# Causal and window mask of the late attention steps moved from a VectorE multiply after the exponential into the PSUM accumulation of the scores

A Trainium2 kernel in raw Bass for eight cores, reviewed for correctness before it was run.

## The reference

~~~python
import jax, jax.numpy as jnp
from jax import lax
import numpy as np
D_MODEL = 1024
BATCH = 4
SEQ = 4096
DEPTH = 1
HEAD_DIM = 64
HEADS_PER_GROUP = D_MODEL // 128
ATT_GROUPS = ((128, 1), (512, 4), (2048, 16))
N_ATT_GROUPS = len(ATT_GROUPS)
N_ATT_HEADS = N_ATT_GROUPS * HEADS_PER_GROUP
ATT_WIDTH = N_ATT_HEADS * HEAD_DIM
ATT_OUT_WIDTH = HEADS_PER_GROUP * HEAD_DIM
ROT_DIM = HEAD_DIM // 4
ROPE_THETA = 500000.0
Q_BLOCK = 128
POOL_WINDOWS = (2, 4, 8, 16)
POOL_GROUPS = len(POOL_WINDOWS)
POOL_GROUP_WIDTH = D_MODEL // 8
POOL_WIDTH = POOL_GROUPS * POOL_GROUP_WIDTH
IN_WIDTH = 3 * ATT_WIDTH + POOL_WIDTH + 2 * D_MODEL
D_FF = -(-8 * D_MODEL // (3 * 256)) * 256
NORM_EPS = 1e-6
kernel_name = "hybrid_dilated_attn_pool_gated_block"
def rms_norm(x, g):
    xf = x.astype(jnp.float32)
    y = xf * lax.rsqrt(jnp.mean(xf * xf, axis=-1, keepdims=True) + NORM_EPS)
    return (y * g.astype(jnp.float32)).astype(x.dtype)
def partial_rope(x, pos):
    half = ROT_DIM // 2
    inv_freq = ROPE_THETA ** (-jnp.arange(0, ROT_DIM, 2, dtype=jnp.float32) / ROT_DIM)
    ang = pos.astype(jnp.float32)[:, None] * inv_freq[None, :]
    cos = jnp.cos(ang)[None, :, None, :]
    sin = jnp.sin(ang)[None, :, None, :]
    xr = x[..., :ROT_DIM].astype(jnp.float32)
    x1, x2 = xr[..., :half], xr[..., half:]
    rot = jnp.concatenate([x1 * cos - x2 * sin, x2 * cos + x1 * sin], axis=-1)
    return jnp.concatenate([rot.astype(x.dtype), x[..., ROT_DIM:]], axis=-1)
def dilated_attention(q, k, v):
    B, S = q.shape[0], q.shape[1]
    n_blocks = S // Q_BLOCK
    scale = HEAD_DIM ** -0.5
    k_pad = [jnp.pad(k[:, :, g], ((0, 0), (w, 0), (0, 0), (0, 0))) for g, (w, _) in enumerate(ATT_GROUPS)]
    v_pad = [jnp.pad(v[:, :, g], ((0, 0), (w, 0), (0, 0), (0, 0))) for g, (w, _) in enumerate(ATT_GROUPS)]
    q_blocks = q.reshape(B, n_blocks, Q_BLOCK, N_ATT_GROUPS, HEADS_PER_GROUP, HEAD_DIM).transpose(1, 0, 2, 3, 4, 5)
    def block_fn(args):
        n, q_blk = args
        start = n * Q_BLOCK
        qi = jnp.arange(Q_BLOCK)
        outs, lses = [], []
        for g, (w, d) in enumerate(ATT_GROUPS):
            n_keys = w // d + 1
            offs = d * jnp.arange(n_keys)
            idx = qi[:, None] + w - offs[None, :]
            band_k = lax.dynamic_slice_in_dim(k_pad[g], start, Q_BLOCK + w, axis=1)
            band_v = lax.dynamic_slice_in_dim(v_pad[g], start, Q_BLOCK + w, axis=1)
            kg = band_k[:, idx]
            vg = band_v[:, idx]
            valid = ((start + qi)[:, None] - offs[None, :]) >= 0
            s = jnp.einsum('bqhd,bqkhd->bhqk', q_blk[:, :, g], kg,
                           preferred_element_type=jnp.float32) * scale
            s = jnp.where(valid, s, -jnp.inf)
            m = jnp.max(s, axis=-1, keepdims=True)
            p = jnp.exp(s - m)
            l = jnp.sum(p, axis=-1, keepdims=True)
            o = jnp.einsum('bhqk,bqkhd->bhqd', p, vg.astype(jnp.float32)) / l
            outs.append(o)
            lses.append((m + jnp.log(l))[..., 0])
        alpha = jax.nn.softmax(jnp.stack(lses, axis=0), axis=0)
        o = jnp.sum(alpha[..., None] * jnp.stack(outs, axis=0), axis=0)
        return o.transpose(0, 2, 1, 3).astype(q_blk.dtype)
    out = lax.map(block_fn, (jnp.arange(n_blocks), q_blocks))
    return out.transpose(1, 0, 2, 3, 4).reshape(B, S, ATT_OUT_WIDTH)
def multiscale_pool(z):
    B, S = z.shape[0], z.shape[1]
    zf = z.astype(jnp.float32).reshape(B, S, POOL_GROUPS, POOL_GROUP_WIDTH)
    csum = jnp.concatenate([jnp.zeros_like(zf[:, :1]), jnp.cumsum(zf, axis=1)], axis=1)
    outs = []
    for g, w in enumerate(POOL_WINDOWS):
        cg = csum[:, :, g]
        lower = jnp.concatenate([jnp.zeros_like(cg[:, :w - 1]), cg[:, :S + 1 - w]], axis=1)
        count = jnp.minimum(jnp.arange(1, S + 1), w).astype(jnp.float32)
        outs.append((cg[:, 1:] - lower) / count[None, :, None] - zf[:, :, g])
    return jnp.stack(outs, axis=2)
def setup_inputs(seed: int = 0) -> dict:
    key = jax.random.key(seed)
    ks = jax.random.split(key, 16)
    f32 = jnp.float32
    def dense(k, shape, fan_in):
        return jax.random.normal(k, shape, f32) * (fan_in ** -0.5)
    def gain(k, shape):
        return jnp.ones(shape, f32) + 0.02 * jax.random.normal(k, shape, f32)
    return {
        "x": jax.random.normal(ks[0], (BATCH, SEQ, D_MODEL), f32),
        "norm_mix": gain(ks[1], (DEPTH, D_MODEL)),
        "w_in": dense(ks[2], (DEPTH, D_MODEL, IN_WIDTH), D_MODEL),
        "w_pool_group": dense(ks[3], (DEPTH, POOL_GROUPS, POOL_GROUP_WIDTH, POOL_GROUP_WIDTH), POOL_GROUP_WIDTH),
        "pool_scale": gain(ks[4], (DEPTH, POOL_WIDTH)),
        "w_att_branch": dense(ks[5], (DEPTH, ATT_OUT_WIDTH, D_MODEL), ATT_OUT_WIDTH),
        "w_pool_branch": dense(ks[6], (DEPTH, POOL_WIDTH, D_MODEL), POOL_WIDTH),
        "w_out": dense(ks[7], (DEPTH, D_MODEL, D_MODEL), D_MODEL),
        "norm_ffn": gain(ks[8], (DEPTH, D_MODEL)),
        "w_ffn_gate": dense(ks[9], (DEPTH, D_MODEL, D_FF), D_MODEL),
        "w_ffn_up": dense(ks[10], (DEPTH, D_MODEL, D_FF), D_MODEL),
        "w_ffn_down": dense(ks[11], (DEPTH, D_FF, D_MODEL), D_FF),
        "norm_final": gain(ks[12], (D_MODEL,)),
    }
def reference(x, norm_mix, w_in, w_pool_group, pool_scale, w_att_branch, w_pool_branch,
              w_out, norm_ffn, w_ffn_gate, w_ffn_up, w_ffn_down, norm_final):
    B, S, _ = x.shape
    pos = jnp.arange(S)
    h = x
    for l in range(DEPTH):
        u = rms_norm(h, norm_mix[l])
        proj = u @ w_in[l]
        q, k, v, z, g_att, g_pool = jnp.split(
            proj, np.cumsum([ATT_WIDTH, ATT_WIDTH, ATT_WIDTH, POOL_WIDTH, D_MODEL]).tolist(), axis=-1)
        q = partial_rope(q.reshape(B, S, N_ATT_HEADS, HEAD_DIM), pos)
        k = partial_rope(k.reshape(B, S, N_ATT_HEADS, HEAD_DIM), pos)
        grp = (B, S, N_ATT_GROUPS, HEADS_PER_GROUP, HEAD_DIM)
        att = dilated_attention(q.reshape(grp), k.reshape(grp), v.reshape(grp))
        pooled = multiscale_pool(z)
        pooled = jnp.einsum('bsgc,gce->bsge', pooled, w_pool_group[l].astype(jnp.float32))
        pooled = (pooled.reshape(B, S, POOL_WIDTH) * pool_scale[l].astype(jnp.float32)).astype(h.dtype)
        y_att = att @ w_att_branch[l]
        y_pool = pooled @ w_pool_branch[l]
        merged = jax.nn.sigmoid(g_att) * y_att + jax.nn.sigmoid(g_pool) * y_pool
        h = h + merged @ w_out[l]
        f = rms_norm(h, norm_ffn[l])
        h = h + (jax.nn.silu(f @ w_ffn_gate[l]) * (f @ w_ffn_up[l])) @ w_ffn_down[l]
    return rms_norm(h, norm_final)
~~~

## The kernel before

This version passed the check below.

Parts that the change does not touch are left out, as marked.

~~~python
import numpy as np
import concourse.bass as bass
import concourse.mybir as mybir
from concourse.bass_utils import run_bass_kernel_spmd
from contextlib import ExitStack
F32 = mybir.dt.float32
BF16 = mybir.dt.bfloat16
ALU = mybir.AluOpType
AF = mybir.ActivationFunctionType
D = 1024
S = 4096
NT = 2048
DFF = 2816
NJ = 22
EPS = 1e-6
GROUPS = ((128, 1), (512, 4), (2048, 16))
NBLK = (17, 20, 32)
BASE = 16512
UT_H, UT_O, ATT = 0, 8192, 16384
CST, MSK, ONE = 20480, 20608, 21120
A0 = 21248
QK_OFF = (A0, A0 + 3744, A0 + 7968)
V_OFF = (A0 + 2112, A0 + 6048, A0 + 11040)
ACC = A0 + 14112
WP = A0 + 18208
PT = A0 + 21280
RP, RPS, RT1, RT2 = A0 + 22816, A0 + 23584, A0 + 24352, A0 + 24736
TABO = A0 + 25120
NTMP = A0 + 28864
WP2 = A0 + 29888
POOLT = (WP2, A0 + 2048, A0 + 1024, A0)
MERGED, HT4, HT5 = A0 + 3744, A0 + 11936, A0 + 18208
SIG, M12, RING = ACC, ACC + 2048, (TABO, TABO + 2208)
WO = (A0 + 3072, A0 + 24352, A0 + 26656, A0 + 28864, A0 + 29376, A0 + 30912, A0 + 31424, MSK)
ACTT, RS2 = 8192, 19456
FT, SQ2 = ACC, A0
WGU = (TABO, A0 + 3744, A0 + 5792)
WD = (A0 + 7840, A0 + 28192)
SIL = A0 + 10656
OST = (A0 + 27168, A0 + 27680, A0 + 2048, A0 + 2560)
LQK = (4224, 4608, 6144)
TOFF = (0, 2112, 4416)
PIECES = ((2048, 512), (2560, 512), (3072, 512), (1536, 512), (3584, 512), (1024, 512), (512, 512), (0, 512))
# ... lines 44 to 50 left out
class Prog:
    ENGS = ("pe", "act", "dve", "pool", "sp")
    CE = ("pe", "act", "dve")
    def __init__(self, nc, es):
        self.nc, self.es = nc, es
        self.ops = {e: [] for e in self.ENGS}
        self.esem = {e: es.enter_context(nc.semaphore("es_" + e)) for e in self.CE}
# ... lines 58 to 61 left out
    def dsem(self):
        self.nsem += 1
        return DSem(self.es.enter_context(self.nc.semaphore(f"ds{self.nsem}")))
# ... lines 65 to 80 left out
    def dma(self, q, out, in_, ds, after=()):
        waits = self._waits(q, after)
        ds.cnt += 16
        self.ops[q].append((waits, lambda e: e.dma_start(out=out, in_=in_), (ds.sem, 16)))
        t = Tok(ds.sem, ds.cnt)
        self.dma_out.append(t)
# ... lines 87 to 100 left out
    def emit(self):
        with self.nc.Block() as block:
            for e, deco in (("pe", block.tensor), ("act", block.scalar), ("dve", block.vector),
                            ("pool", block.gpsimd), ("sp", block.sync)):
                ops = self.ops[e]
                def body(eng, ops=ops):
                    for waits, fn, inc in ops:
                        for s, v in waits:
                            eng.wait_ge(s, v)
                        if fn is not None:
                            ins = fn(eng)
                            if inc is not None:
                                ins.then_inc(inc[0], inc[1])
                deco(body)
# ... lines 115 to 131 left out
def build_program():
    nc = bass.Bass("TRN2", target_bir_lowering=False)
    dr = lambda n, s, k="ExternalInput": nc.dram_tensor(n, list(s), F32, kind=k).ap()
    T = dict(
# ... lines 136 to 139 left out
        rin=nc.dram_tensor("rin", [2, 32 * 6144], BF16, kind="Internal").ap(),
        rout=nc.dram_tensor("rout", [2, 32 * 6144], BF16, kind="Internal").ap())
    with ExitStack() as es:
        P = Prog(nc, es)
# ... lines 144 to 146 left out
def _body(nc, es, P, T):
    x, w_in, tab, cst, msk, wpg, wab, wpb, wout, wgu, wd, oT, rin, rout = [
        T[k] for k in ("x", "w_in", "tab", "cst", "msk", "wpg", "wab", "wpb", "wout", "wgu", "wd", "oT", "rin", "rout")]
    nview = [0]
    def at(name, off, n, dt):
        return nc.alloc_sbuf_tensor_at(name, [128, n], dt, offset=BASE + 4 * off)[:, :]
    ps_s = es.enter_context(nc.psum_tensor("ps_s", [128, 1024], F32))
    ps_o = es.enter_context(nc.psum_tensor("ps_o", [128, 1024], F32))
    ps_p = es.enter_context(nc.psum_tensor("ps_p", [128, 2048], F32))
    PSB = [ps_s[:, 0:512], ps_s[:, 512:1024], ps_o[:, 0:512], ps_o[:, 512:1024]] + \
          [ps_p[:, 512 * i:512 * i + 512] for i in range(4)]
    def f32(name, off, n):
        nview[0] += 1
        return at(f"{name}{nview[0]}", off, n, F32)
    def bf(name, off, n):
        nview[0] += 1
        return at(f"{name}{nview[0]}", off, n, BF16)
    def mm(out, lhsT, rhs, start, stop, after=()):
        return P.op("pe", lambda e: e.matmul(out, lhsT=lhsT, rhs=rhs, start=start, stop=stop), after)
    def mmx(out, lhsT, rhs, start, stop, after=()):
        return P.op("pe", lambda e: e.matmul(out, lhsT=lhsT, rhs=rhs, start=start, stop=stop,
                                             skip_group_check=True), after)
    def act(out, in_, func, after=(), **kw):
        return P.op("act", lambda e: e.activation(out=out, in_=in_, func=func, **kw), after)
    def tt(out, in0, in1, op, after=()):
        return P.op("dve", lambda e: e.tensor_tensor(out=out, in0=in0, in1=in1, op=op), after)
    def stt(out, in0, scalar, in1, op0, op1, after=()):
        return P.op("dve", lambda e: e.scalar_tensor_tensor(out=out, in0=in0, scalar=scalar, in1=in1,
                                                            op0=op0, op1=op1), after)
    uth = at("uth", UT_H, 16384, BF16).rearrange("p (c t) -> p c t", c=8)
    uto = at("uto", UT_O, 16384, BF16).rearrange("p (c t) -> p c t", c=8)
    att = at("att", ATT, 8192, BF16).rearrange("p (c t) -> p c t", c=4)
    cstv = at("cst_s", CST, 128, F32)
    mskv = at("msk_s", MSK, 1024, BF16)
    onev = at("one_s", ONE, 128, BF16)
    tabv = at("tab_s", TABO, 7488, BF16)
    wpv = [at(f"wp{i}", o, 3072, BF16).rearrange("p (c n) -> p c n", c=8) for i, o in enumerate((WP, WP + 1536, WP2))]
    t_cst = P.dma("sp", cstv, cst, P.dsem())
    t_one = P.op("dve", lambda e: e.memset(onev, 1.0 / D))
    def tile_of(w, o, c, n):
        return w[:, o:o + c * n].rearrange("p (c n) -> p c n", c=c)
# ... lines 188 to 195 left out
    def take_bank():
        k = nbank[0] % banks[0]
        nbank[0] += 1
        return k, PSB[4 + k]
    xbuf = [at("xs0", ATT, 4096, F32), at("xs1", ACC, 4096, F32), at("xs2", QK_OFF[2], 4096, F32)]
    rsv = [at(f"rs{j}", NTMP + 512 * j, 512, F32) for j in range(2)]
    d_x = [P.dsem() for _ in PIECES]
    d_xh = [[P.dsem(), P.dsem()] for _ in range(2)]
# ... lines 204 to 223 left out
    def squares(i, c0=0, c1=8):
        ts = []
        for c in range(c0, c1):
            o, p = u_of(i)[:, c, :], piece[i][:, c, :]
            ts.append(tt(o, p, p, ALU.mult, after=[t_ld[i][c // 4]]) if (i == 1 and c in (1, 3)) or (i == 2 and c % 2) else
                      act(o, p, AF.Square, after=[t_ld[i][c // 4]]))
        return ts
    def half_squares(h):
        u = [uto[:, c, 256 * h:256 * h + 256] for c in range(8)]
        return [tt(u[c], piece0[h][:, c, :], piece0[h][:, c, :], ALU.mult, after=[t_ld[0][h]]) if c % 2 else
                act(u[c], piece0[h][:, c, :], AF.Square, after=[t_ld[0][h]]) for c in range(8)]
    def half_piece(h, ts):
        u = [uto[:, c, 256 * h:256 * h + 256] for c in range(8)]
        k, ps = take_bank()
        t = None
        for c in range(8):
            t = mm(ps[:, 0:256], onev, u[c], c == 0, c == 7, after=[ts[c], t_one, bank_free[k]])
        r = rsv[0][:, 256 * h:256 * h + 256]
        bank_free[k] = act(r, ps[:, 0:256], AF.Ln, after=[t, t_cst], scale=1.0, bias=cstv[:, 96:97])
        t = act(r, r, AF.Exp, after=[bank_free[k]], scale=-0.5)
        for c in range(8):
            t_uh[h][c] = t_uc[0][c] = t_u[0] = stt(u[c], piece0[h][:, c, :], cstv[:, c:c + 1], r, ALU.mult, ALU.mult,
                                                   after=[t])
    def normalize(i, ts):
        n = PIECES[i][1]
        k, ps = take_bank()
        t = None
        for c in range(8):
            t = mm(ps[:, 0:n], onev, u_of(i)[:, c, :], c == 0, c == 7, after=[ts[c], t_one, bank_free[k]])
        r = rsv[i % 2][:, 0:n]
        t_ln = act(r, ps[:, 0:n], AF.Ln, after=[t, t_cst, t_u[i - 2] if i > 1 else None], scale=1.0,
                   bias=cstv[:, 96:97])
        bank_free[k] = t_ln
        t = act(r, r, AF.Exp, after=[t_ln], scale=-0.5)
        for c in range(8):
            t_uc[i][c] = t_u[i] = stt(u_of(i)[:, c, :], piece[i][:, c, :], cstv[:, c:c + 1], r, ALU.mult, ALU.mult,
                                      after=[t])
    qk = [at(f"qk{g}", QK_OFF[g], LQK[g], BF16) for g in range(3)]
    vs = [at(f"v{g}", V_OFF[g], NBLK[g] * 192, BF16).rearrange("p (b k) -> p b k", k=192) for g in range(3)]
    acc2 = at("acc", ACC, 4096, F32).rearrange("p (e t) -> p e t", e=2)
    acc = [acc2[:, e, :] for e in range(2)]
    pts = [at(f"pt{i}", PT + 512 * i, 1024, BF16) for i in range(3)]
    rp, rps = at("rp", RP, 1536, BF16), at("rps", RPS, 1536, BF16)
    rt1, rt2 = at("rt1", RT1, 384, F32), at("rt2", RT2, 384, F32)
    ntm = [at(f"ntm{i}", NTMP + 512 * i, 512, F32) for i in range(2)]
    t_ones = [None] * 3
    def ones_of(g, after=()):
        t_ones[g] = P.op("dve", lambda e: e.memset(vs[g][:, :, 64:128], 1.0), after)
    slot_free = [None] * 3
    t_v = [None] * 12
    t_rope = [None] * 12
    def qk_item(u, wcol, src, col, n, dst, d, i_src=None):
        def emit():
            k, ps = take_bank()
            t = None
            for c in range(8):
                t = mm(ps[:, 0:n], wpv[u % 3][:, c, wcol:wcol + 128], src[:, c, col:col + n], c == 0, c == 7,
                       after=[t_wp[u], bank_free[k], i_src[c] if i_src else None])
            bank_free[k] = act(dst, by_residue(ps[:, 0:n], d), AF.Copy, after=[t, slot_free[u % 3]])
        return emit
    def v_item(u, batch, i_src=None, on_act=False):
        g = u % 3
        d = GROUPS[g][1]
        def emit():
            k, ps = take_bank()
            t = None
            for i, (b, src, s0) in enumerate(batch):
                for c in range(8):
                    t = mm(ps[:, i * 128:(i + 1) * 128], src[:, c, s0:s0 + 127 * d + 1:d], wpv[u % 3][:, c, 256:384],
                           c == 0, c == 7, after=[t_wp[u], bank_free[k], i_src[c] if i_src else None])
            nb, b0 = len(batch), batch[0][0]
            by = batch[1][0] - b0 if nb > 1 else 1
            outv = vs[g][:, b0:b0 + by * (nb - 1) + 1:by, :].rearrange("p b (h k) -> p b h k", k=64)[:, :, 0:3:2, :]
            inv = ps[:, 0:nb * 128].rearrange("p (b h k) -> p b h k", b=nb, h=2)
            if u < 2 and not on_act:
                t_v[u] = bank_free[k] = P.op("dve", lambda e: e.tensor_copy(out=outv, in_=inv), [t, slot_free[g]])
            else:
                t_v[u] = bank_free[k] = act(outv, inv, AF.Copy, after=[t, slot_free[g]])
# ... lines 302 to 308 left out
    def rope_gather(u):
# ... lines 310 to 315 left out
        for e in range(2):
            t = P.dma("sp", rows[16 * e:16 * e + 16, :], qk[g][64 * e:64 * e + 16, :], d_r[0], after=[t_q])
        t2 = P.dma("sp", rp[:, 0:n // 4], fine, d_r[1], after=[t, rope_free[0]])
        for e in range(2):
# ... lines 320 to 324 left out
    def rope_turn(u, t_in):
# ... lines 326 to 329 left out
        def stretch(j):
            c = slice(j * h, j * h + h)
            tc = tabv[:, TOFF[g] + j * h:TOFF[g] + j * h + h]
            tsn = tabv[:, TOFF[g] + n // 4 + j * h:TOFF[g] + n // 4 + j * h + h]
            t1 = tt(rt1[:, 0:h], rp[:, c], tc, ALU.mult, after=[t_in, t_tab[g], st[0]])
            t2 = tt(rt2[:, 0:h], rps[:, c], tsn, ALU.mult, after=[st[0]])
            st[0] = tt(rp[:, c], rt1[:, 0:h], rt2[:, 0:h], ALU.add, after=[t1, t2])
            if j == 3:
                s = rout[u % 2, 0:32 * n]
                ts = P.dma("pool", s.rearrange("(p x) -> p x", x=n // 4), rp[:, 0:n // 4], d_r[2], after=[st[0]])
                rows = s.rearrange("(q x) -> q x", x=n)
                for e in range(2):
                    t_rope[u] = P.dma("pool", qk[g][64 * e:64 * e + 16, :], rows[16 * e:16 * e + 16, :], d_r[3], after=[ts])
                rope_free[0] = ts
        for j in range(4):
            turns.append((n_item[0] + TURN + j, stretch, j))
    def v_blocks(g):
        d = GROUPS[g][1]
        blocks = []
        for b in range(16):
            r, qb = divmod(b, 16 // d)
            blocks.append((b, uto, r + 128 * d * qb))
        for r in range(d):
            blocks.append((16 + r, uth, 2048 - 128 * d + r))
        return blocks
    def own_item(u, typ, m, i_src=None):
        g = u % 3
        d = GROUPS[g][1]
        return qk_item(u, 128 * typ, uto, 512 * m, 512, own_dst(qk[g][:, 2048 * typ:2048 * typ + 2048], d, m), d, i_src)
    def halo_item(u, m=0, i_src=None):
        g = u % 3
        d = GROUPS[g][1]
        h = 128 * d
        if g == 2:
            return qk_item(u, 128, uth, 512 * m, 512, own_dst(qk[g][:, 4096:6144], d, m), d, i_src)
        return qk_item(u, 128, uth, 2048 - h, h, by_residue_dst(qk[g][:, 4096:4096 + h], d), d, i_src)
    def unit_items(u):
        g = u % 3
        items = [own_item(u, typ, m) for typ in range(2) for m in range(4)]
        items += [halo_item(u, m) for m in range(4 if g == 2 else 1)]
        nqk = len(items)
        blocks = v_blocks(g)
        items += [v_item(u, blocks[b0:b0 + 4]) for b0 in range(0, len(blocks), 4)]
        return items, nqk
    s_free = [[None], [None]]
    pt_free = [None] * 3
    o_free = [None, None]
    acc_t = [None, None]
    att_done = [None] * 4
    norm_q = []
    nstep = [0]
    pend = []
    nt_free = [None, None]
    def step_blocks(g, s):
        if g == 1:
            r, q0 = s // 2, 2 * (s % 2)
            return [(4 * r + q, 4 * r + q - 1 if q else 16 + r) for q in (q0, q0 + 1)]
        if g == 0:
            return [(b, b - 1 if b else 16) for b in (2 * s, 2 * s + 1)]
        return [(b, 16 + b) for b in (2 * s, 2 * s + 1)]
    def mask_of(g, s):
        o = 0 if g == 2 else (256 if (s == 0 or (g == 1 and s % 2 == 0)) else 512)
        return mskv[:, o:o + 512].unsqueeze(1).broadcast_to([128, 2, 512])
    def scores(u, s, k=0):
        g = u % 3
        ps = (ps_s[:, :], ps_p[:, 1024:2048])[k]
        i = nstep[0] % 3
        nstep[0] += 1
        t = None
        for q, (b, pb) in enumerate(step_blocks(g, s)):
            for kb, c0 in ((pb, 0), (b, 128)):
                for e in range(2):
                    pr = slice(64 * e, 64 * e + 64)
                    o = 512 * e + 256 * q + c0
                    t = mm(ps[:, o:o + 128], qk[g][pr, 2048 + 128 * kb:2048 + 128 * kb + 128],
                           qk[g][pr, 128 * b:128 * b + 128], True, True, after=[t_rope[u]] + s_free[k])
        t = act(pts[i], ps, AF.Exp, after=[t, pt_free[i]], scale=0.125)
        s_free[k] = [t]
        both = pts[i].rearrange("p (e k) -> p e k", e=2)
        t_m = tt(both, both, mask_of(g, s), ALU.mult, after=[t, t_msk])
        pend.append((u, s, i, t_m))
    def weighted(item):
        u, s, i, t_m = item
        g = u % 3
        sp = u // 3
        m = s // 2
        tl = None
        for q, (b, pb) in enumerate(step_blocks(g, s)):
            for e in range(2):
                c = 256 * (s % 2) + 128 * q
                o = ps_o[:, 512 * e + c:512 * e + c + 128]
                p0 = 512 * e + 256 * q
                mmx(o, vs[g][:, pb, 64 * e:64 * e + 128], pts[i][:, p0:p0 + 128], s % 2 == 0 and q == 0, False,
                    after=[t_m, t_v[u], t_ones[g], o_free[e]])
                tl = mmx(o, vs[g][:, b, 64 * e:64 * e + 128], pts[i][:, p0 + 128:p0 + 256], False,
                         s % 2 == 1 and q == 1)
        pt_free[i] = tl
        if s == 7:
            slot_free[g] = tl
        if s % 2 == 0:
            return
        po = chunk_cont(ps_o[:, :], g)
        av = chunk_view(acc2, g, m)
        if g == 0:
            t = P.op("dve", lambda e: e.tensor_copy(out=av, in_=po), [tl, att_done[m]])
        else:
            t = tt(av, po, av, ALU.add, after=[tl, acc_t[0]])
        acc_t[:] = o_free[:] = [t, t]
        if u % 3 == 2 and m == 3:
            for c in range(4):
                norm_q.append((sp, c))
    def finish(sp, c):
        j = c % 2
        nt = ntm[j]
        cols = slice(512 * c, 512 * c + 512)
        den = [acc[0][64:128, cols], acc[1][0:64, cols]]
        t = None
        for e in range(2):
            t = act(nt[64 * e:64 * e + 64, :], den[e], AF.Ln, after=[acc_t[0], acc_t[1], nt_free[j]])
        t = act(nt, nt, AF.Exp, after=[t], scale=-1.0)
        for e in range(2):
            pr = slice(64 * e, 64 * e + 64)
            att_done[c] = tt(att[pr, sp, cols], acc[e][pr, cols], nt[pr, :], ALU.mult, after=[t])
        nt_free[j] = att_done[c]
    steps = [(u, s) for u in range(12) for s in range(8)]
# ... lines 455 to 457 left out
    LAG, TURN = 15, 5
    def pair_mode(on):
        banks[0] = 2 if on else 4
        nbank[0] = 0
        if on:
            s_free[1] = bank_free[2:4]
        else:
            bank_free[2:4] = s_free[1] * 2
    due = [False]
    def finish_due():
        if due[0] and norm_q:
            finish(*norm_q.pop(0))
        due[0] = False
    def do_step():
        finish_due()
        if banks[0] == 2:
            while pend:
                weighted(pend.pop(0))
            for k in range(2):
                scores(*steps.pop(0), k)
            since[0], need[0] = 0, 3
        else:
            if len(pend) > 1:
                weighted(pend.pop(0))
            u, s = steps.pop(0)
            scores(u, s)
            since[0], need[0] = 0, 1 + s % 2 if even[0] is None else even[0]
        due[0] = True
    def run(item, u_done=None):
        item()
        n_item[0] += 1
        if u_done is not None:
            to_gather.append(u_done)
        if to_gather and not turns:
            v = to_gather.pop(0)
            t_in = rope_gather(v)
            rope_turn(v, t_in)
            t_in0.append(t_in)
            ready[v] = n_item[0] + (LAG if v else 13)
        if turns and turns[0][0] <= n_item[0]:
            turns[0][1](turns[0][2])
            turns.pop(0)
        since[0] += 1
        if since[0] == 2:
            finish_due()
        if since[0] >= need[0] and steps and ready[steps[0][0]] is not None and ready[steps[0][0]] <= n_item[0]:
            if steps[0] == (0, 0):
                pair_mode(True)
            do_step()
    def retire(u):
        while steps and steps[0][0] <= u:
            do_step()
        while pend and pend[0][0] <= u:
            weighted(pend.pop(0))
    def load_wp(u, after=None):
        t_wp.append(P.dma("pool", wpv[u % 3], tile_of(w_in, 3072 * u, 8, 384), d_wp[u % 3],
                          after=[Tok(P.esem["pe"], P.ecnt["pe"])] if after is None else after))
    zw = [at(f"zw{gz}", WP + 512 * gz, 1024, BF16).rearrange("p (c n) -> p c n", c=8) for gz in range(4)]
    wpgv = at("wpgs", WP + 2048, 512, BF16)
    ones_of(0)
    ones_of(1)
# ... lines 519 to 525 left out
    def half_items(h):
        def own_half(typ):
            return qk_item(0, 128 * typ, uto, 256 * h, 256, qk[0][:, 2048 * typ + 256 * h:2048 * typ + 256 * h + 256], 1,
                           t_uh[h])
        return [own_half(0), own_half(1), v_item(0, b0[2 * h:2 * h + 2], t_uh[h])]
# ... lines 531 to 543 left out
    for k, item in enumerate(of(1, 0) + of(0, 1) + of(1, 1)):
        run(item)
        if k == 1:
            normalize(1, sq[1])
            t_ld.append(load_piece(3))
            load_wp(2, [t_ld[2][1]])
            t_msk = P.dma("pool", mskv, msk, P.dsem(), after=[t_ld[3][1]])
        if k == 3:
            sq.append(squares(2))
# ... lines 553 to 557 left out
    def behind(k, i):
        if k == 1:
# ... lines 560 to 564 left out
            if i in (2, 3):
                t_tab.append(load_tab(i - 2, [t_ld[i + 2][1]]))
        if k == 3 and i < 4:
            sq.append(squares(i + 2))
        if i == 4 and k in (3, 5):
            sq6.extend(squares(6, 2 * k - 6, 2 * k - 2))
    sq6, sq7 = [], []
# ... lines 572 to 622 left out
    finish_turns()
    pair_mode(False)
    t_it = Tok(P.esem["pe"], P.ecnt["pe"])
    zbuf = [[f32("zbuf_", (2 * i + k) * 528, 528) for k in range(2)] for i in range(4)]
# ... lines 627 to 631 left out
    for gz in range(4):
        for c in range(8):
            t_halo = mm(psh[:, 16 * gz:16 * gz + 16], zw[gz][:, c, :], uth[:, c, 2032:2048], c == 0, c == 7,
                        after=[t_zw[gz], bank_free[kh]])
    halo_tok = [act(zbuf[gz][0][:, 0:16], psh[:, 16 * gz:16 * gz + 16], AF.Copy, after=[t_halo]) for gz in range(4)]
# ... lines 637 to 644 left out
    def pooled(gz, tg, z, t_z, t_halo):
# ... lines 646 to 649 left out
        for lvl in range(gz + 1):
            nxt, nlo = tab2[lvl % 2], lo + sh
            t_c = tt(nxt[:, nlo:528], cur[:, nlo:528], cur[:, nlo - sh:528 - sh], ALU.add,
                     after=[t_c, t_halo, tab_last[0]])
            cur, lo = nxt, nlo
            sh *= 2
        t_p = stt(pre[i], cur[:, 16:528], 1.0 / 2 ** (gz + 1), z[:, 16:528], ALU.mult, ALU.subtract,
                  after=[t_c, pre_free[i]])
        if tg == 0:
            t_f = tt(t16, cur[:, 16:32], cstv[:, 28 + gz * 16:28 + gz * 16 + 16], ALU.mult, after=[t_p])
            t_p = tt(pre[i][:, 0:16], t16, z[:, 16:32], ALU.subtract, after=[t_f])
        zb_free[gz][tg % 2] = tab_last[0] = t_p
        b1_pend.append((gz, i, slice(tg * 512, tg * 512 + 512), t_p))
    def z_item(gz, tg):
        def emit():
            if len(b1_pend) > 2:
                pool_mm()
            cols = slice(tg * 512, tg * 512 + 512)
            kb = tg % 2
            z, zn = zbuf[gz][kb], zbuf[gz][1 - kb]
            k, psz = take_bank()
            t = None
            for c in range(8):
                t = mm(psz[:], zw[gz][:, c, :], uto[:, c, cols], c == 0, c == 7, after=[bank_free[k]])
            t_z = act(z[:, 16:528], psz[:], AF.Copy, after=[t, zb_free[gz][kb]])
            bank_free[k] = t_z
            t_hn = act(zn[:, 0:16], z[:, 512:528], AF.Copy, after=[t_z, zb_free[gz][1 - kb]]) if tg < 3 else None
            late.append((gz, tg, z, t_z, halo_tok[gz]))
            halo_tok[gz] = t_hn
        return emit
    def pool_mm():
        gz, i, cols, t_p = b1_pend.pop(0)
        k, psp = take_bank()
        pre_free[i] = mm(psp[:], wpgv[:, gz * 128:(gz + 1) * 128], pre[i], True, True,
                         after=[t_p, t_wpg, bank_free[k]])
        t_pl[0] = bank_free[k] = act(poolt[gz][:, cols], psp[:], AF.Copy,
# ... lines 686 to 713 left out
    def gate_item(n):
        it, h = divmod(n, 2)
        dc, tg = iters[it]
        def emit(later=None):
            k, ps = take_bank()
            t = None
            for c in range(8):
                t = mm(ps[:], ring[dc % 2][h][:, c, :], uto[:, c, tg * 512:tg * 512 + 512], c == 0, c == 7,
                       after=[t_gg[dc], bank_free[k]])
            if later is None:
                tanh(k, ps, t)
            else:
                later.append((tanh, k, ps, t))
        def tanh(k, ps, t):
            free = [None] if it == 0 else zb_free[4 - it] if it < 5 else [tab_last[0]] if it == 5 else [slot_free[1]]
            t_sig[it][h] = bank_free[k] = act(sigl[it][h], ps[:], AF.Tanh, after=[t] + list(free), scale=0.5)
        return emit
    def yp_item(it, k=None):
        dc, tg = iters[it]
        def emit(k=k):
            k, ps = take_bank() if k is None else (k, PSB[4 + k])
            t = None
            for c in range(4):
                t = mm(ps[:], ring[dc % 2][3][:, c, :], poolt[c][:, tg * 512:tg * 512 + 512], c == 0, c == 3,
                       after=[t_pb[dc], t_pl[0], bank_free[k]])
            t_yp[it] = bank_free[k] = stt(sigl[it][1], sigl[it][1], 1.0, ps[:], ALU.add, ALU.mult,
                                          after=[t, t_sig[it][1]])
        return emit
    t_dv = Tok(P.esem["dve"], P.ecnt["dve"])
    load_gates(0, [t_dv])
    load_ab(0, [])
    load_pb(0, [])
    own, vown = items[0:8], items[12:16]
    for item in own[0:4]:
        run(item)
    retire(9)
    z = [z_item(gz, tg) for gz in (3, 2, 1, 0) for tg in range(4)]
    g = [gate_item(n) for n in range(16)]
    yp = [yp_item(it, None if it < 6 else it - 4) for it in range(8)]
    mix = [x_ for k in range(4) for x_ in (own[4 + k], z[k])] + [x_ for k in range(4) for x_ in (vown[k], z[4 + k])]
    mix += [x_ for k in range(4) for x_ in (g[k], z[8 + k])] + [x_ for k in range(3) for x_ in (z[12 + k], g[4 + k])] + [z[15]]
    even[0] = 3
    for k, item in enumerate(mix):
        prev = late.pop(0) if late else None
        run(item, 11 if item is own[7] else None)
        if prev:
            pooled(*prev)
        if item is vown[3]:
            t_wlast[0] = pe_now()[0]
        if k == 18:
            finish_turns()
            load_gates(1, [t_rope[11]])
            load_ab(1, [])
            load_pb(1, [])
        if steps and steps[0][0] == 11:
            even[0] = 0
    left = [g[7]]
    while late:
        run(left.pop(0))
        pooled(*late.pop(0))
    while b1_pend or steps:
        if steps:
            do_step()
        if b1_pend:
            pool_mm()
        if left:
            left.pop(0)()
    for item in left:
        item()
    load_gates(2, pe_now())
    while pend:
        weighted(pend.pop(0))
    for it in range(4):
        yp[it]()
    load_pb(2, pe_now())
    def all_toks():
        return [Tok(P.esem[e], P.ecnt[e]) for e in P.CE]
    t_b1 = all_toks()
    ht = [f32("ht_", (UT_H + c * 2048) if c < 4 else HT4 if c == 4 else HT5 + 2048 * (c - 5), 2048) for c in range(8)]
    d_h = P.dsem()
    x_own = [x[:, 0:4096].rearrange("p (h c t) -> p h c t", h=2, c=8)] + \
            [x[:, o:o + 4096].rearrange("p (c t) -> p c t", c=8) for o in (4096, 8192, 16384)]
    wo = [bf("wo_", WO[i], 1024).rearrange("p (c n) -> p c n", c=8) for i in range(8)]
    sgfree = [None, None]
    mfree = [None, None]
    pfree = [[s_free[0][0], s_free[0][0], o_free[0], o_free[1]], list(bank_free)]
    t_mg = {}
    def gates(it):
        dc, tg = iters[it]
        s = it % 2
        ga, gp = ring[dc % 2][0:2]
        cols = slice(tg * 512, tg * 512 + 512)
        bA, bP = PSB[4 * s], PSB[4 * s + 1]
        tA = tP = None
        for c in range(8):
            tA = mm(bA[:], ga[:, c, :], uto[:, c, cols], c == 0, c == 7, after=[t_gg[dc], pfree[s][0]])
        for c in range(8):
            tP = mm(bP[:], gp[:, c, :], uto[:, c, cols], c == 0, c == 7, after=[pfree[s][1]])
        def tanhs():
            pfree[s][0] = act(sig[s][0], bA[:], AF.Tanh, after=[tA, sgfree[s], att_done[3]], scale=0.5)
            pfree[s][1] = act(sig[s][1], bP[:], AF.Tanh, after=[tP], scale=0.5)
        return tanhs
    def light(it):
# ... lines 817 to 820 left out
        for c in range(4):
            t = mm(PSB[k][:], ring[dc % 2][2][:, c, :], att[:, c, cols], c == 0, c == 3,
                   after=[t_ab[dc], pfree[0][k], att_done[tg]])
        t_m1 = pfree[0][k] = stt(sigl[it][0], sigl[it][0], 1.0, PSB[k][:], ALU.add, ALU.mult, after=[t, t_sig[it][0]])
        t_mg[tg] = tt(merged[:, dc, cols], sigl[it][0], sigl[it][1], ALU.add, after=[t_m1, t_yp[it]])
    def branches(it):
        dc, tg = iters[it]
# ... lines 828 to 832 left out
        for c in range(4):
            tYA = mm(bYA[:], ab[:, c, :], att[:, c, cols], c == 0, c == 3, after=[t_ab[dc], pfree[s][2], att_done[tg]])
        for c in range(4):
            tYP = mm(bYP[:], pb[:, c, :], poolt[c][:, cols], c == 0, c == 3, after=[t_pb[dc], pfree[s][3]])
        t_m1 = stt(m12[s][0], sig[s][0], 1.0, bYA[:], ALU.add, ALU.mult, after=[tYA, pfree[s][0], mfree[s], att_done[3]])
        t_m2 = stt(m12[s][1], sig[s][1], 1.0, bYP[:], ALU.add, ALU.mult, after=[tYP, pfree[s][1]])
        pfree[s][2], pfree[s][3] = t_m1, t_m2
        sgfree[s] = t_m2
        t_mg[tg] = mfree[s] = tt(merged[:, dc, cols], m12[s][0], m12[s][1], ALU.add, after=[t_m1, t_m2])
    t_wo, later = [], []
    finish(*norm_q.pop(0))
# ... lines 844 to 846 left out
    for it in range(32):
# ... lines 848 to 856 left out
        if it == 2:
            for tanh, k, ps, t in later:
                tanh(k, ps, t)
        if it == 3:
            g[12]()
# ... lines 862 to 873 left out
        if 8 <= it < 30:
            gates(it + 2)()
        if it % 4 == 1 and 8 < it < 24:
            load_gates((it + 2) // 4 + 2, pe_now())
        if it % 4 == 3 and it < 24:
            load_ab(it // 4 + 2, pe_now())
            if it > 8:
                load_pb(it // 4 + 2, [])
        if it == 7:
            P.wait("sp", all_toks())
        if 7 <= it < 23 and it % 2:
            c = (it - 7) // 2
            t_h = [P.dma("sp", ht[c][:, 512 * m:512 * m + 512].rearrange("p (h t) -> p h t", h=2) if m == 0 else
# ... lines 887 to 911 left out
    C = dict(gi=0, di=0, ofree2=[None] * 4, act=[None, None])
    Q = dict(a=None, f=[None, None], o=[None, None], t=None)
    def square(c, in_, n, k, after, last=7):
# ... lines 915 to 918 left out
        t = act(sqf[j][:, 0:n], in_, AF.Square, after=list(after) + [Q["f"][j]])
        Q["t"] = Q["f"][j] = tt(sqo[k][:, 0:n] if c == last else sqa[:, 0:n], sqa[:, 0:n], sqf[j][:, 0:n], ALU.add,
                                after=[t, Q["t"], Q["o"][k] if c == last else None])
        if c == last:
            Q["a"] = Q["t"]
        return Q["t"]
    def mean(t_sq, k, psb, free=None):
        t = Q["o"][k] = mm(psb[:], onev, sqo[k], True, True, after=[t_sq, t_one, free])
        return t
    def root2(rsv, psb, after):
        t_ln = act(rsv, psb[:], AF.Ln, after=after, scale=1.0, bias=cstv[:, 96:97])
        return t_ln, act(rsv, rsv, AF.Exp, after=[t_ln], scale=-0.5)
    def ft_op(tg, c, after):
        return stt(ftv[:, c, tg % 2 * 512:tg % 2 * 512 + 512], ht[c][:, tg * 512:tg * 512 + 512], cstv[:, 8 + c:9 + c],
                   rs2[tg % 2], ALU.mult, ALU.mult, after=after)
    def norm_parts(tg0):
        st = dict(first=None, mm=None, sq=None)
        def ht_of(tg, c):
            return ht[c][:, tg * 512:tg * 512 + 512]
# ... lines 938 to 944 left out
        def sums(tg):
            def emit():
                st["mm"] = Q["o"][tg] = mm(PSB[4 + tg], onev, sqo[tg], True, True, after=[st["sq"], t_one])
            return emit
        parts = []
# ... lines 950 to 952 left out
    def c2(pp, t_ft, parts, bank_free=(None, None)):
# ... lines 954 to 956 left out
        for jb in range(11):
            if pp == 0 and jb < 2:
                (wblk, t_w), i = C["alt"][jb], None
            else:
# ... lines 961 to 964 left out
            for jj in range(2):
                j = 2 * jb + jj
                for tl_ in range(2):
# ... lines 968 to 972 left out
                    for c in range(8):
                        tG = mm(bG[:], wblk[:, c, jj * 256:jj * 256 + 128], ftv[:, c, lc], c == 0, c == 7,
                                after=[t_w, t_ft, gufree[s][0]])
                    for c in range(8):
                        tU_ = mm(bU[:], wblk[:, c, jj * 256 + 128:jj * 256 + 256], ftv[:, c, lc], c == 0, c == 7,
                                 after=[gufree[s][1]])
                    t_s = act(sil[s], bG[:], AF.Silu, after=[tG, silfree[s]])
                    gufree[s][0] = t_s
                    t_a = tt(actt[:, j, lc], bU[:], sil[s], ALU.mult, after=[tU_, t_s])
                    gufree[s][1] = C["act"][tl_] = t_a
                    silfree[s] = t_a
                    if parts:
                        parts.pop(0)()
            if i is not None:
                gfree[i] = [Tok(P.esem["pe"], P.ecnt["pe"])]
    def c3(pp, t_sums, t_rs):
# ... lines 989 to 994 left out
        for db in range(4):
# ... lines 996 to 998 left out
            for dd in range(2):
                dc = 2 * db + dd
                for tl_ in range(2):
# ... lines 1002 to 1007 left out
                    for j in range(NJ):
                        t = mm(PSB[4 + b][:], wdv[i][:, j, dd * 128:dd * 128 + 128], actt[:, j, lc], j == 0, j == NJ - 1,
                               after=[t_w, C["act"][tl_], C["ofree2"][b]])
                    C["ofree2"][b] = tt(ht[dc][:, cols], PSB[4 + b][:], ht[dc][:, cols], ALU.add, after=[t])
                    for _ in range(2 if it > 4 and fts else 0):
                        t_ft = ft_op(*fts.pop(0))
            dfree[i] = [Tok(P.esem["pe"], P.ecnt["pe"])]
        return t_ft
    def c3_last(t_sums):
# ... lines 1017 to 1023 left out
        def add_fins(r, cols, n, t_ex):
            for dc in range(8):
                def fin(dc=dc, r=r, cols=cols, n=n, t_ex=t_ex):
                    k = fk[0] % 10
                    fk[0] += 1
                    t_o = t_fin[0] = stt(ostl[k][:, 0:n], ht[dc][:, cols], cstv[:, 16 + dc:17 + dc], r, ALU.mult,
                                         ALU.mult, after=[t_ex, ostf[k]])
                    ostf[k] = P.dma("sp", oT[dc * 128:(dc + 1) * 128, cols], ostl[k][:, 0:n], od[k], after=[t_o])
                    out_toks.append(ostf[k])
                fin_q.append(fin)
        def root(r, ps, after):
            t_ln = act(r, ps, AF.Ln, after=after + [t_fin[0]], scale=1.0, bias=cstv[:, 96:97])
            return t_ln, act(r, r, AF.Exp, after=[t_ln], scale=-0.5)
        for tg in range(2):
# ... lines 1038 to 1125 left out
_NC_CACHE = {}
# ... lines 1127 to 1215 left out
~~~

## The change

The late attention steps (rest of unit 10, all of unit 11) overlap with the pooling and gate work that loads VectorE, so the change removes the mask multiply over each 1024-column probability tile there. `add_masks` derives a 128x128 identity from the causal mask by differencing its columns. It then rewrites the 0/1 mask in place as 0/-32768. Each later `scores` call first puts the mask into both score banks with an identity matmul, adds the scores onto it, and lets the exponential send masked entries to zero.

~~~diff
--- before.py
+++ after.py
@@ -386,26 +386,42 @@
             return [(4 * r + q, 4 * r + q - 1 if q else 16 + r) for q in (q0, q0 + 1)]
         if g == 0:
             return [(b, b - 1 if b else 16) for b in (2 * s, 2 * s + 1)]
         return [(b, 16 + b) for b in (2 * s, 2 * s + 1)]
+    def mask_off(g, s):
+        return 0 if g == 2 else (256 if (s == 0 or (g == 1 and s % 2 == 0)) else 512)
+    t_add = []
+    unit = at("unit", ONE + 64, 128, BF16)
+    def add_masks():
+        P.op("dve", lambda e: e.tensor_copy(out=unit[:, 0:1], in_=mskv[:, 256 + 128:256 + 129]), [t_msk])
+        tt(unit[:, 1:128], mskv[:, 385:512], mskv[:, 384:511], ALU.subtract)
+        t_add.append(P.op("dve", lambda e: e.tensor_scalar(out=mskv, in0=mskv, scalar1=-1.0, scalar2=32768.0,
+                                                           op0=ALU.add, op1=ALU.mult)))
     def mask_of(g, s):
-        o = 0 if g == 2 else (256 if (s == 0 or (g == 1 and s % 2 == 0)) else 512)
+        o = mask_off(g, s)
         return mskv[:, o:o + 512].unsqueeze(1).broadcast_to([128, 2, 512])
     def scores(u, s, k=0):
         g = u % 3
         ps = (ps_s[:, :], ps_p[:, 1024:2048])[k]
         i = nstep[0] % 3
         nstep[0] += 1
         t = None
+        if t_add:
+            o = mask_off(g, s)
+            for e in range(2):
+                mmx(ps[:, 512 * e:512 * e + 512], unit, mskv[:, o:o + 512], True, False, after=t_add + s_free[k])
         for q, (b, pb) in enumerate(step_blocks(g, s)):
             for kb, c0 in ((pb, 0), (b, 128)):
                 for e in range(2):
                     pr = slice(64 * e, 64 * e + 64)
                     o = 512 * e + 256 * q + c0
-                    t = mm(ps[:, o:o + 128], qk[g][pr, 2048 + 128 * kb:2048 + 128 * kb + 128],
-                           qk[g][pr, 128 * b:128 * b + 128], True, True, after=[t_rope[u]] + s_free[k])
+                    t = mmx(ps[:, o:o + 128], qk[g][pr, 2048 + 128 * kb:2048 + 128 * kb + 128],
+                            qk[g][pr, 128 * b:128 * b + 128], not t_add, True, after=[t_rope[u]] + s_free[k])
         t = act(pts[i], ps, AF.Exp, after=[t, pt_free[i]], scale=0.125)
         s_free[k] = [t]
+        if t_add:
+            pend.append((u, s, i, t))
+            return
         both = pts[i].rearrange("p (e k) -> p e k", e=2)
         t_m = tt(both, both, mask_of(g, s), ALU.mult, after=[t, t_msk])
         pend.append((u, s, i, t_m))
     def weighted(item):
@@ -757,8 +773,10 @@
         prev = late.pop(0) if late else None
         run(item, 11 if item is own[7] else None)
         if prev:
             pooled(*prev)
+        if k == 9:
+            add_masks()
         if item is vown[3]:
             t_wlast[0] = pe_now()[0]
         if k == 18:
             finish_turns()
~~~

## The check

The check is the build for the chip, then a run in the instruction-level simulator with its race detector on. The run must end, and the outputs must be finite and agree with the reference within bounds. The ways it can end:

A. it passes
B. a data race: two accesses to the same memory (SBUF, PSUM or DRAM) that nothing orders, a PSUM bank conflict among them
C. a semaphore race: a wait that different increments can meet, or an increment or clear that is not ordered with a wait and can change what the wait sees
D. deadlock or hang: instructions wait on each other for ever, whether the build finds the cycle, the simulator stops, or the run times out
E. NaN or inf turns up in an output or on the way
F. wrong values: finite, but they differ from the reference by more than the check allows
G. a read of memory that was never written or still holds another tile's data, or an access out of bounds
H. the build refuses the kernel: no space, an operand or instruction that the hardware rules do not allow, or a check of the builder such as low-precision accumulation
I. the chip stops the program with an error

## The review, before the run

**Mask algebra.** Scores are `ps[key, query]`, since `lhsT` is k and `rhs` is q. Columns 384:512 are the current-block part of the layout (`o=256`, q=0, `c0=128`; also `o=0`, q=1), so column j holds ones for p <= j. Column 384 is therefore e_0, and `mskv[:, 385:512] - mskv[:, 384:511]` gives e_1 to e_127. `unit` is the exact identity, and the matmul reproduces the mask in the key-by-query layout that the multiply used. Offsets 0/256/512 are unchanged in `mask_off`.

**Numerics.** (m-1)*32768 is 0 or -32768, both exact in bf16. A masked entry reaches Exp near 0.125*(-32768) = -4096 and gives 0, with no inf. An unmasked entry adds 0. Each query keeps its diagonal key, so the denominator is not zero.

**PSUM.** Each mask matmul covers exactly one bank (`512*e:512*e+512`) with start=True. Four 128-column score matmuls per bank then run with start=`not t_add`, which is False. By the Trainium skill's PSUM page, the start clears the bank's bits and writes all 512 columns, so every later write adds. No score matmul restarts the bank in between. The mask matmul waits on `s_free[k]`, the Exp that last read the banks. By then `pair_mode(False)` has run, so only `ps_s` is used. The group check is skipped on both kinds of matmul.

**Mode switch.** `t_add` is filled at trace time after item k=9. Steps traced earlier multiply, and later ones add. Entries already in `pend` keep their `t_m`, so nothing is masked twice or missed.

**`unit` storage.** `onev` is 128 bf16, or 64 words, at 21120. `unit` takes 21184 to 21248, which is exactly `A0`. No visible tile uses that gap. The pooling scratch such as `t16` is declared in omitted lines, and a tile placed there would clash. The free `uth` area is the likelier home. Both slices, 0:1 and 1:128, are written, so no column is left unwritten.

**`mskv` and `unit` ordering.** PE waits on `t_add`, the VectorE count after the third operation. A cumulative count covers the two `unit` writes as well. The first operation waits on `t_msk`, which covers the DMA for all three. The later reuse of MSK by `WO[7]` follows the last step; any PE count or attention-result token taken then covers the mask matmuls.

**Least trusted place.** The in-place `tensor_scalar` on `mskv` has no `after`. It follows the copy and the subtract that read the same bytes, and earlier mask multiplies too. All are VectorE, so this is write-after-read inside one in-order queue. No operation reads another's result: the third reads DMA-written data and `unit` is not read on VectorE. The hazard the skill's VectorE page measures is read-after-write, which is absent here. The base code usually tokens such reuse (`mfree`, `tab_last`), so a detector that also demands a wait for same-engine write-after-read would object.

**`pts` and lost synchronisation.** `pts[i]` is now written only by ScalarE after `pt_free[i]`, and `weighted` waits on that Exp token. PE no longer waits on VectorE every step, but `o_free` still ties it to the accumulator operation of each chunk. The visible reuse of gates, `acc`, `ntm` and `zbuf` carries explicit tokens.

**Counts and deadlock.** Each new operation makes one increment through `P.op`. Every wait names an operation traced earlier, so no cycle can form.

**Build.** Shapes agree: [128,128] against [128,512] into one bank, bf16 operands, one partition quadrant start. The odd-column bf16 slices are element-aligned. The unit tensor is an overlay placed like the others.

Chances: A 75%, B 14%, C 0.5%, D 1%, E 1%, F 4%, G 2%, H 2%, I 0.5%.

Forecast: A

## The result

The version failed with a data race.

~~~text
RaceCondition: Single-core race (core 0)
WRITE(msk_s_47) without proper synchronization with prior op READ(msk_s_47) which is DVE instruction #404, but this WRITE is only synchronized with DVE instructions through #401.
Prior Instruction I-11752 : DVE TensorTensor out=[dt.bfloat16@pt1_66_set:[[1024, 128], [1, 1024]]] in=[dt.bfloat16@pt1_66_set:[[1024, 128], [1, 1024]], dt.bfloat16@msk_s_47_set+512:[[1024, 128], [0, 2], [1, 512]]] op=AluOpType.mult  update:S[es_dve]++1
Current Instruction I-11755 : DVE TensorScalarPtr out=[dt.bfloat16@msk_s_47_set:[[1024, 128], [1, 1024]]] in=[dt.bfloat16@msk_s_47_set:[[1024, 128], [1, 1024]], -1, 32768] op0=AluOpType.add reverse0=False op1=AluOpType.mult reverse1=False apply_transpose=False is_tensor_scalar_addr=False is_scalar_tensor_tensor=False is_tensor_tensor_scan=False negate_second_output=False  update:S[es_dve]++1
~~~

## The repair

A later version passed the same check. Against the failing version:

~~~diff
--- before.py
+++ after.py
@@ -389,19 +389,20 @@
         return [(b, 16 + b) for b in (2 * s, 2 * s + 1)]
     def mask_off(g, s):
         return 0 if g == 2 else (256 if (s == 0 or (g == 1 and s % 2 == 0)) else 512)
     t_add = []
     unit = at("unit", ONE + 64, 128, BF16)
     def add_masks():
         P.op("dve", lambda e: e.tensor_copy(out=unit[:, 0:1], in_=mskv[:, 256 + 128:256 + 129]), [t_msk])
         tt(unit[:, 1:128], mskv[:, 385:512], mskv[:, 384:511], ALU.subtract)
         t_add.append(P.op("dve", lambda e: e.tensor_scalar(out=mskv, in0=mskv, scalar1=-1.0, scalar2=32768.0,
-                                                           op0=ALU.add, op1=ALU.mult)))
+                                                           op0=ALU.add, op1=ALU.mult),
+                          [Tok(P.esem["dve"], P.ecnt["dve"])]))
     def mask_of(g, s):
         o = mask_off(g, s)
         return mskv[:, o:o + 512].unsqueeze(1).broadcast_to([128, 2, 512])
     def scores(u, s, k=0):
         g = u % 3
         ps = (ps_s[:, :], ps_p[:, 1024:2048])[k]
         i = nstep[0] % 3
         nstep[0] += 1
         t = None
~~~

## Why

**The lines.** `add_masks` issues three VectorE operations. The first is a `tensor_copy` that reads `mskv` and waits on `[t_msk]`. The second is `tt(unit[:, 1:128], mskv[:, 385:512], mskv[:, 384:511], ALU.subtract)`, with no `after`. The third is the `tensor_scalar` that rewrites all of `mskv` in place, also with no `after`. Earlier attention steps read the same bytes on the same engine through `tt(both, both, mask_of(g, s), ALU.mult, after=[t, t_msk])`.

**How the message arises.** The prior instruction is one of those mask multiplies, a TensorTensor with `op=AluOpType.mult`, VectorE instruction #404. It reads `msk_s_47` through a broadcast of two. The current instruction is the `tensor_scalar`, which writes `msk_s_47` whole, 1024 columns per partition. The detector counts an earlier VectorE operation as finished only if a wait or an explicit drain proves it. The proven prefix ends at #401, so the read by #404 is still open when the write starts.

Nothing after #404 moves that prefix forward. The copy waits only on `t_msk`, the old mask load, which the multiply had already waited on. The subtract and the rewrite wait on nothing. The ids 11752 and 11755 leave room for exactly two instructions, which fits the copy and the subtract standing between the two named ones. It also fits trip k = 9 of the `mix` loop. In that trip `late` is empty when `prev` is taken, so no `pooled` work comes between a step traced inside `run` and `add_masks`.

The copy and the subtract read `mskv` as well, and the rewrite has no wait on them either. The tool names only the one pair, so whether those pairs would be reported by themselves was not run.

**The repair.** One argument is added: `[Tok(P.esem["dve"], P.ecnt["dve"])]`. It is evaluated while the `tensor_scalar` is being traced, so it stands for the VectorE count after the subtract. The rewrite therefore waits until the subtract, the copy, the multiply #404 and every earlier mask multiply have raised `es_dve`. The message shows `update:S[es_dve]++1` on the multiply, so that count does stand for its completion. The wait cannot block itself, because the count precedes the rewrite's own increment.

This is a real ordering edge between the reads and the write, so it cures what the detector reported and does not merely hide it. It also covers the copy and the subtract, which a token for the multiply alone would not.

**What has nothing to do with it.** The repaired version passes with everything else unchanged. That clears the placement of `unit` at `ONE + 64`, the identity built from column differences, the value 32768, the mask matmul with start=True followed by score matmuls that add, the `skip_group_check` form, and the early return in `scores`.

**Not settled.** Which wait supplied the prefix through #401 is not shown. The body of `_waits` is left out.

## On a chip

Nothing shown demonstrates harm. The VectorE page of the Trainium skill measures a same-engine read-after-write going stale without a semaphore and says that the pipeline drain is no data-visibility fence, but it measures no write-after-read between two instructions. Here the queue is in order and the code puts two more VectorE operations between the reported read and the write, so harm from that pair looks unlikely, and the subtract directly before the rewrite is the closer case; neither was run on a chip.

## The review in hindsight

The review named the exact operation and hazard under "Least trusted place", then chose A and gave B 14%. The sentence "All are VectorE, so this is write-after-read inside one in-order queue" is true. The step that went wrong is the weight put on it: the forecast took program order on one engine to be probably enough for the detector, although the review said that a detector which demands a wait would object.

The printed code argues against that. In `rope_turn`, `t2 = tt(rt2[:, 0:h], rps[:, c], tsn, ALU.mult, after=[st[0]])` waits, from the second stretch on, on a VectorE token alone. The operation behind that token is the previous stretch's add, which read `rt2`. That is a same-engine write-after-read, and it carries an explicit wait. `mfree[s]` in `branches` and `tab_last[0]` in `pooled` do the same work.

The review noticed this habit ("The base code usually tokens such reuse") but let it raise the chance of a race to 14% and no further. Read as a rule, it sets the bare `tensor_scalar` apart from those lines.

Its other conclusions, on mask algebra, PSUM accumulation, `unit` storage and the mode switch, are borne out by the passing repair, which changes none of them.

## What to carry to other kernels

When a change rewrites a buffer in place that was read-only until then, list every earlier reader, those on the same engine included, and find the wait that proves each one finished. This race detector did not accept program order on VectorE: the proven prefix ended at #401 and the read was #404. Here, where the earlier readers were all on VectorE, a wait on that engine's own current count just before the rewrite passed the check; readers on another engine are not covered by such a count and have to be looked up separately. When neighbouring code carries same-engine tokens for plain buffer reuse, a new write without one deserves the forecast and not a footnote.
